# A change to a kernel

A Trainium2 kernel in raw Bass. Each change is traced through the code before it is run; then its result is given, and at the end why.

## The inputs

From the reference program:

~~~python
D_MODEL = 1024
BATCH = 1
SEQ = 1024
DEPTH = 1
DEC_BATCH = 8
DEC_SEQ = 1
PAST_LEN = 2048
PAGE_SIZE = 128
HEAD_DIM = 64
N_HEADS = D_MODEL // HEAD_DIM
NSA_HEADS = N_HEADS // 2
RET_HEADS = N_HEADS - NSA_HEADS
KV_GROUPS = 2
HPG = NSA_HEADS // KV_GROUPS
CMP_BLK = 32
CMP_STRIDE = 16
CMP_HID = 4 * HEAD_DIM
SEL_BLK = 64
SEL_TOPN = 16
WINDOW = 512
Q_BLK = 128
RET_CHUNK = 128
D_FF = ((8 * D_MODEL + 3 * 256 - 1) // (3 * 256)) * 256
NSA_W = NSA_HEADS * HEAD_DIM
KV_W = KV_GROUPS * HEAD_DIM
GATE_W = NSA_HEADS * 3
RET_W = RET_HEADS * HEAD_DIM
IN_COLS = NSA_W + 6 * KV_W + GATE_W + 4 * RET_W
SPLITS = [NSA_W, NSA_W + 6 * KV_W, NSA_W + 6 * KV_W + GATE_W,
          NSA_W + 6 * KV_W + GATE_W + RET_W, NSA_W + 6 * KV_W + GATE_W + 2 * RET_W,
          NSA_W + 6 * KV_W + GATE_W + 3 * RET_W]
ROPE_THETA = 10000.0
RMS_EPS = 1e-6
kernel_name = 'hybrid_nsa_retention_decode_step'
_drawn_inputs = setup_inputs
def setup_inputs(seed: int = 0) -> dict:
    key = jax.random.key(seed)
    ks = jax.random.split(key, 24)
    n_pages = PAST_LEN // PAGE_SIZE
    n_pool = (DEC_BATCH * n_pages * 5) // 4
    wbuf = min(WINDOW, PAST_LEN)
    f32 = jnp.float32
    def nrm(k, shape, s=1.0):
        return jax.random.normal(k, shape, f32) * s
    page_table = jax.random.permutation(ks[5], n_pool)[: DEC_BATCH * n_pages].reshape(DEC_BATCH, n_pages).astype(jnp.int32)
    return {
        'x_prompt': nrm(ks[0], (BATCH, SEQ, D_MODEL)),
        'x_sample': nrm(ks[1], (DEC_BATCH, DEC_SEQ, D_MODEL)),
        'cache_kv': nrm(ks[2], (DEPTH, n_pool, PAGE_SIZE, 4, KV_GROUPS, HEAD_DIM)),
        'cache_win': nrm(ks[3], (DEPTH, DEC_BATCH, wbuf, 2, KV_GROUPS, HEAD_DIM)),
        'state_ret': nrm(ks[4], (DEPTH, DEC_BATCH, RET_HEADS, HEAD_DIM, HEAD_DIM)),
        'page_table': page_table,
        'ln1': 1.0 + nrm(ks[6], (DEPTH, D_MODEL), 0.02),
        'w_in': nrm(ks[7], (DEPTH, D_MODEL, IN_COLS), D_MODEL ** -0.5),
        'cmp_pos_k': nrm(ks[8], (DEPTH, CMP_BLK, HEAD_DIM), 0.1),
        'cmp_w1_k': nrm(ks[9], (DEPTH, CMP_BLK * HEAD_DIM, CMP_HID), (CMP_BLK * HEAD_DIM) ** -0.5),
        'cmp_w2_k': nrm(ks[10], (DEPTH, CMP_HID, HEAD_DIM), CMP_HID ** -0.5),
        'cmp_pos_v': nrm(ks[11], (DEPTH, CMP_BLK, HEAD_DIM), 0.1),
        'cmp_w1_v': nrm(ks[12], (DEPTH, CMP_BLK * HEAD_DIM, CMP_HID), (CMP_BLK * HEAD_DIM) ** -0.5),
        'cmp_w2_v': nrm(ks[13], (DEPTH, CMP_HID, HEAD_DIM), CMP_HID ** -0.5),
        'w_out': nrm(ks[14], (DEPTH, D_MODEL, D_MODEL), D_MODEL ** -0.5),
        'ln2': 1.0 + nrm(ks[15], (DEPTH, D_MODEL), 0.02),
        'w_gate': nrm(ks[16], (DEPTH, D_MODEL, D_FF), D_MODEL ** -0.5),
        'w_up': nrm(ks[17], (DEPTH, D_MODEL, D_FF), D_MODEL ** -0.5),
        'w_down': nrm(ks[18], (DEPTH, D_FF, D_MODEL), D_FF ** -0.5),
        'ln_f': 1.0 + nrm(ks[19], (D_MODEL,), 0.02),
    }
def setup_inputs(seed=0):
    import zlib
    import numpy as np
    out = dict(_drawn_inputs(seed))
    spreads = {}
    factors = {'cmp_pos_k': 24.172, 'cmp_pos_v': 2.735, 'ln2': 4.082, 'ln_f': 8.03}
    for name, (base, spread) in spreads.items():
        noise = np.random.default_rng([zlib.crc32(name.encode()), seed]).standard_normal(out[name].shape)
        drawn = base * np.exp(spread * noise) if base else spread * noise
        out[name] = __import__('jax').numpy.asarray(drawn.astype(out[name].dtype))
    for name, factor in factors.items():
        out[name] = (out[name] * factor).astype(out[name].dtype)
    return out
~~~

## The kernel

This version passes the check below. Parts that the changes do not touch are left out, as marked.

~~~python
from contextlib import ExitStack
import concourse.bass as bass
import numpy as np
from concourse import mybir
F32 = mybir.dt.float32
F32R = mybir.dt.float32r
BF16 = mybir.dt.bfloat16
I32 = mybir.dt.int32
ALU = mybir.AluOpType
ACT = mybir.ActivationFunctionType
AX = mybir.AxisListType
P = 128
DM = 1024
KT = DM // P
SEQ = 1024
NB_SEQ = 8
# ... lines 17 to 19 left out
HD = 64
NT = 9
TP = SEQ // P
TOK = SEQ + NB_SEQ
# ... lines 24 to 28 left out
CH = 16
HCH = CH // 2
NEG = -1e30
NSEL = 33
NRANK = 30
# ... lines 34 to 41 left out
NRAW = 5
NSLOT = 6
FP = 8
PARTS = [(0, 8), (8, 7), (15, 7)]
CORE = P + DM + 256 + 8 * TOK + NSLOT * DM
# ... lines 47 to 53 stand in the diff
    lg = np.log((1.0 - 2.0 ** (-5.0 - np.arange(8, dtype=np.float32))).astype(np.float32)).astype(np.float64)
# ... lines 55 to 81 left out
NCONST = constants().shape[1]
N_EARLY = CONST["causal"][0] - P
N_LATE = CONST["kdec"][0]
# ... lines 85 to 88 left out
        self.nc, self.ctx, self.by_name, self.own_counts = nc, ctx, {}, {}
# ... lines 90 to 93 left out
    def wait(self, engine, name, value):
        if value > 0:
            engine.wait_ge(self[name], value)
# ... lines 97 to 101 left out
        self.engine, self.sem, self.counts, self.name = engine, s[name], s.own_counts, name
    def after(self, instruction):
        self.counts[self.name] = self.counts.get(self.name, 0) + 1
        instruction.then_inc(self.sem, 1)
        self.engine.wait_ge(self.sem, self.counts[self.name])
class Room:
    def __init__(self, arena, start):
        self.arena, self.at = arena, start
    def __call__(self, n):
        v = self.arena[:, self.at:self.at + n]
        self.at += n
        assert self.at <= self.arena.shape[1], self.at
        return v
def rows(t):
    return P if t < TP else NB_SEQ
def place_core(nc, ctx):
    core = ctx.enter_context(nc.sbuf_tensor("core", [P, CORE], F32))
    m = Named()
    m.banks = ctx.enter_context(nc.psum_tensor("banks", [P, 8, 512], F32))
    room = Room(core, 0)
    m.ident = room(P)
    m.lnb = room(DM)
    m.small = room(256)
    m.mixT = room(8 * TOK).rearrange("p (k t) -> p k t", k=8)
# ... lines 126 to 128 left out
def place_constants(m, cst, start):
    def const_of(name):
        at, n = CONST[name]
        return cst[:, at - start:at - start + n] if start <= at and at + n <= start + cst.shape[1] else None
    m.cst = cst
    m.kdec, m.gchunk, m.gone = const_of("kdec"), const_of("gchunk"), const_of("gone")
    m.causal, m.edge, m.group = const_of("causal"), const_of("edge"), const_of("group")
    if const_of("rope") is not None:
        m.rope = const_of("rope").rearrange("p (t s d) -> p t s d", t=NT, s=3)
    if const_of("dec") is not None:
        m.dec = const_of("dec").rearrange("p (h i) -> p h i", h=8)
        m.qdec = const_of("qdec").rearrange("p (h i) -> p h i", h=4)
    if const_of("cmp") is not None:
        m.cmp_mask = const_of("cmp").rearrange("p (t n) -> p t n", t=TP)
        m.tie = const_of("tie").rearrange("p (j i) -> p j i", j=NRANK)
def place_hidden(nc, ctx, m):
    halves = ctx.enter_context(nc.sbuf_tensor("hidden", [P, 16 * TOK + 16 * 512], F32R))
    room = Room(halves, 0)
# ... lines 147 to 164 left out
    room = Room(ctx.enter_context(nc.sbuf_tensor("kept", [P, KEPT], F32,
                                                 side="right")), 0)
    m.qbd = room(64).rearrange("p (b r) -> p b r", b=8)
    m.vsel = room(SEQ).rearrange("p (t n) -> p t n", t=TP)
    m.vwin = room(SEQ).rearrange("p (t n) -> p t n", t=TP)
    m.gates = room(NT * GW).rearrange("p (t n) -> p t n", t=NT)
    m.ksnew = room(8)
    m.gs = room(24).rearrange("p (b n) -> p b n", b=8)
    m.vcbP = room(128)
# ... lines 174 to 177 left out
def place_keys(nc, ctx, m):
    n = CONST["rope"][1]
    a = Room(ctx.enter_context(nc.sbuf_tensor("keys", [P, n + 4 * 512], F32, side="right")), 0)
# ... lines 181 to 183 left out
    room = Room(ctx.enter_context(nc.sbuf_tensor("turned_rows", [P, 6 * SEQ], F32, side="right")), 0)
# ... lines 185 to 202 stand in the diff
    m.w2twice = b(256).rearrange("p (m n) -> p m n", m=2)
# ... lines 204 to 221 left out
    m.kstage = [[m.pool[:, 2048 * a + 1024 * g:2048 * a + 1024 * g + 1024] for g in range(2)] for a in range(2)]
# ... lines 223 to 240 stand in the diff
    m.h2T = [room(8 * TOK).rearrange("p (k t) -> p k t", k=8) for _ in range(2)]
    start = room.at
    m.aT = [room(FP * TOK).rearrange("p (f t) -> p f t", f=FP) for _ in range(2)]
# ... lines 244 to 246 left out
    m.mix = [[x.rearrange("p (k t) -> p k t", k=8) for x in pair] for pair in m.wring]
    m.xr, m.dh = m.slot[2:4], m.slot[4:6]
    late = Room(halves, 0)
# ... lines 250 to 258 left out
def turns(n):
# ... lines 260 to 264 left out
    return sum(turns(k) for k in range(n))
def ret_before(n):
    return sum(is_ret(k) for k in range(n))
# ... lines 268 to 275 left out
    return sum(8 if isinstance(kind, tuple) else 2 for kind in CHUNKS[:ch + 1])
def stored_before(n):
    return sum(stored(k) for k in range(n % NRAW, n, NRAW))
def vkeep_before(n):
    return sum(1 for k in range(n) if CHUNKS[k // NT] in ("kv", "win") and k % NT < TP)
# ... lines 281 to 287 left out
        done = pe.matmul(out, left[a], right[b], start=(first and i == 0), stop=(last and i == 2))
    return done
def round_to_hi(act, hi, x):
    return act.activation(hi, x, ACT.Copy)
def rest_to_lo(engine, lo, x, hi):
    return engine.tensor_tensor(lo, x, hi.bitcast(F32), ALU.subtract)
# ... lines 294 to 298 left out
def stage_project(nc, s, m, io, first, end):
    wait = s.wait
# ... lines 301 to 308 left out
        main, rest = m.wstage[ch >= 4]
        return main[:, 512 * k:512 * k + WIDTH[ch]] if k < KT - 1 else rest[:, 0:WIDTH[ch]]
    with nc.Block() as block:
# ... lines 312 to 478 left out
        def _(dve):
# ... lines 480 to 508 left out
            for n in steps:
# ... lines 510 to 572 left out
                if here(k) and is_ret(k):
# ... lines 574 to 576 left out
                    for h2 in range(2):
# ... lines 578 to 581 left out
                        else:
                            last = dve.scalar_tensor_tensor(out=m.state[hp][at, :], in0=m.state[hp][at, :],
# ... lines 584 to 676 left out
TURNS = turn_uses()
# ... lines 678 to 683 stand in the diff
    wait = s.wait
    NPG = PAST // PAGE
    CMP, SEL, WINC = slice(0, 127), slice(127, 2176), slice(2176, 2688)
    SR = m.SR[0:8, :]
    bst = m.bst[0:8, :]
    NR = NB_SEQ * 8
# ... lines 690 to 692 left out
    ro, rk8, prod, qs = (m.rsm[0:NR, HD * j:HD * j + HD] for j in range(4))
# ... lines 694 to 698 left out
    with nc.Block() as block:
        @block.sync
        def _(sp):
            sp.dma_start(m.pages[0:1, :], io.table).then_inc(s["pages_in"], 16)
            for x, done in enumerate(("b_w_first", "b_w_in0")):
                dst, src = (w.rearrange("p (a k) n -> p a k n", a=4)[:, :, 2 * x:2 * x + 2, :] for w in (m.w1[0], io.w1[0]))
                for a in range(4):
                    sp.dma_start(dst[:, a, :, :], src[:, a, :, :]).then_inc(s[done], 16)
# ... lines 707 to 740 left out
            for step in STEPS_B:
                if step == 0:
                    load_blocks(1)
                    sp.dma_start(S0, io.state_in).then_inc(s["r_state_in"], 16)
                    sp.dma_start(m.cst, io.const[:, N_LATE:]).then_inc(s["const_in"], 16)
# ... lines 746 to 762 left out
            for what in range(2):
                for g in range(2):
# ... lines 765 to 770 stand in the diff
                page = [pool.value_load(m.pages[0:1, x:x + 1], min_val=0, max_val=NPOOL - 1)
# ... lines 772 to 799 left out
            pool.wait_ge(s["const_in"], 48)
# ... lines 801 to 806 stand in the diff
                pe.wait_ge(s[f"b_w_in{kv}"], 48 if kv else 128)
# ... lines 808 to 891 left out
            def values(q):
                pe.wait_ge(s["b_scaled"], q)
                wait(pe, "b_vc_kept", q + 2 if q + 1 <= NB_SEQ else q + 1)
                for i in range(21):
                    last = pe.transpose(m.banks[:, 5, 8 * i:8 * i + 8], SR[:, P * i:P * i + P], m.ident[0:8, 0:8])
                last.then_inc(s["pt_done"], 1)
                if q + 1 <= NB_SEQ:
                    first_keys(q + 1)
                pe.wait_ge(s["pt_kept"], q)
                pe.wait_ge(s["values_in"], 16 * NPG * q)
                pe.wait_ge(s["last_values_in"], 32 * q)
                for i in range(21):
                    v = m.vcb[q % 2] if i == 0 else m.selv[:, (i - 1) // HCH, (i - 1) % HCH, :] if i <= CH else m.winv[:, i - 1 - CH, :]
                    last = pe.matmul(m.banks[0:8, 4, 0:128], m.PT[:, 8 * i:8 * i + 8], v, start=(i == 0), stop=(i == 20))
                last.then_inc(s["pv_done"], 1)
# ... lines 907 to 959 left out
        def _(act):
# ... lines 961 to 976 left out
            def keep_turned(q, kv, parts=range(4)):
                nch = chunks_of(q)
                if 2 * q + kv:
                    act.wait_ge(s["b_hidden"], 2 * q + kv)
                for i in parts:
                    u = TURN_AT["kv"[kv], q, i]
                    act.wait_ge(s["b_turned"], u + 1)
                    act.activation(m.XT.rearrange("p (h j) g c -> p j h g c", h=2)[:, i, :, :, 0:nch],
                                   m.banks[:, u % 2, :].rearrange("p (g c h) -> p h g c", g=2, h=2)[:, :, :, 0:nch],
                                   ACT.Copy).then_inc(s["b_kept_act"], 1)
            def gelu(q, kv):
                nb = chunks_of(q) - 1
                act.wait_ge(s["b_hidden"], 2 * q + kv + 1)
                wait(act, "b_vc", q)
                for mt in range(2):
                    act.activation(m.G[kv][:, mt, 0:2 * nb], m.banks[:, 2 + mt, 0:2 * nb], ACT.Gelu_apprx_tanh,
                                   bias=m.cbias[:, 2 * mt + kv:2 * mt + kv + 1]).then_inc(s["b_gelu"], 1)
            keep_turned(0, 0)
            for hp in range(4):
                act.wait_ge(s["r_sums"], hp + 1)
                act.activation(m.rst[:, 16 * hp:16 * hp + 16], m.rst[:, 16 * hp:16 * hp + 16], ACT.Sqrt,
                               bias=m.small[:, 64:65], scale=1.0 / HD).then_inc(s["r_rms"], 1)
            for step in STEPS_B:
                q = step - 2
                if 1 <= q <= NB_SEQ:
                    act.wait_ge(s["b_win_max"], q)
                    act.activation(SR[:, WINC], SR[:, WINC], ACT.Exp, bias=bst[:, 3:4],
# ... lines 1004 to 1009 stand in the diff
                if step == 0:
# ... lines 1011 to 1016 left out
                if 1 <= q <= NB_SEQ:
# ... lines 1018 to 1026 left out
                    act.activation(SR[:, CMP], SR[:, CMP], ACT.Exp, bias=bst[:, 0:1],
                                   accum_out=bst[:, 1:2]).then_inc(s["b_cmp_exp"], 1)
                q = step
                if q in SEQS_B:
# ... lines 1031 to 1045 left out
                    if q:
                        act.activation(kc[:, 127:128], m.ksnew[:, q - 1:q], ACT.Copy)
                        act.activation(kc[:, 0:nb], m.banks[:, 4, 0:nb], ACT.Copy).then_inc(s["b_kc_kept"], 1)
                    else:
                        act.wait_ge(s["b_cleared"], 2)
                        turned = m.banks[:, 4, 0:128].rearrange("p (g n) -> p g n", g=2)[:, :, 0:nb]
                        round_to_hi(act, m.kcbP[:, :, 0, 0:nb], turned)
                        act.activation(m.kcb[0].rearrange("p (g n) -> p g n", g=2)[:, :, 0:nb], turned, ACT.Copy
                                       ).then_inc(s["b_kc_kept"], 1)
# ... lines 1055 to 1060 stand in the diff
            own.after(dve.memset(m.blkm[0:8, :], 0.0))
            dve.memset(m.kcbP.bitcast(F32), 0.0).then_inc(s["b_cleared"], 1)
            dve.memset(m.vcbP, 0.0).then_inc(s["b_cleared"], 1)
            for hp in range(4):
                o, sums = m.oall[hp], m.rst[:, 16 * hp:16 * hp + 16]
# ... lines 1066 to 1069 left out
            for hp in range(4):
                heads_o, sums = m.oall[hp].rearrange("p t (h d) -> p (t h) d", h=2), m.rst[:, 16 * hp:16 * hp + 16]
# ... lines 1072 to 1074 left out
                dve.tensor_tensor(m.oall[hp], m.oall[hp], m.gall[hp], ALU.mult).then_inc(s["r_gated"], 1)
# ... lines 1076 to 1100 left out
            def inverse(total, gate, out):
                own.after(dve.tensor_scalar(total, total, 1e-30, None, ALU.max))
                own.after(dve.reciprocal(total, total))
                if gate is not None:
                    own.after(dve.tensor_tensor(out, total, gate, ALU.mult))
# ... lines 1106 to 1119 left out
            for step in STEPS_B:
                q = step - 2
                if 1 <= q <= NB_SEQ:
# ... lines 1123 to 1127 left out
                    dve.tensor_scalar(SR[:, SEL], SR[:, SEL], bst[:, 8:9], None, ALU.mult).then_inc(s["b_scaled"], 1)
                    dve.wait_ge(s["pt_done"], q)
                    wait(dve, "pv_done", q - 1)
# ... lines 1131 to 1139 stand in the diff
                    keep_keys(q, range(0 if q == 1 else 2, 5))
                    dve.wait_ge(s["sc_kept"], 6 * (q - 1) + 1)
                    dve.tensor_reduce(bst[:, 0:1], SR[:, CMP], AX.X, ALU.max, negate=True).then_inc(s["b_cmp_max"], 1)
                    dve.wait_ge(s["sc_kept"], 6 * q)
                    dve.tensor_reduce(bst[:, 3:4], SR[:, WINC], AX.X, ALU.max, negate=True).then_inc(s["b_win_max"], 1)
                    dve.wait_ge(s["b_cmp_exp"], q)
                    inverse(bst[:, 1:2], None, None)
                    dve.tensor_scalar(m.pcn[0:8, 0:127], SR[:, CMP], bst[:, 1:2], None, ALU.mult).then_inc(s["b_pc"], 1)
# ... lines 1148 to 1157 left out
                    other = imp.unsqueeze(1).broadcast_to((8, NRANK, NRANK))
# ... lines 1159 to 1166 left out
                    for half in range(2):
                        keys = SR[:, 128 + 1024 * half:1152 + 1024 * half].rearrange("p (t b c) -> p t b c", t=HCH, c=8)
                        added = dve.tensor_tensor(
                            keys, keys, m.blkm[0:8, 16 * half:16 * half + 16].unsqueeze(1).unsqueeze(3).broadcast_to(keys.shape),
# ... lines 1171 to 1225 stand in the diff
        for g in range(2):
            at = 256 * g + HD * k
            sp.dma_start(slot[HD * g:HD * g + HD, :], io.w_out[at:at + HD, :]).then_inc(s[name], 16)
    else:
# ... lines 1230 to 1242 stand in the diff
        edge = [(0, P, "edge")] if br == 2 and t >= 4 else []
# ... lines 1244 to 1283 stand in the diff
                                             start=(v == 0), stop=(v == 1 and not mask))
                        if mask:
                            add = {"cmp": m.cmpb16[:, t, :], "causal": m.causalb, "edge": m.edgeb}[mask]
# ... lines 1287 to 1437 stand in the diff
    if what == 0:
# ... lines 1439 to 1444 left out
def stage_mix_out(nc, s, m, io):
    wait = s.wait
    with nc.Block() as block:
        @block.sync
        def _(sp):
# ... lines 1450 to 1452 left out
            for i in range(NT + 1):
                if i < NT:
# ... lines 1455 to 1460 left out
                    sp.dma_start(m.xr[i % 2][0:rows(i), :], src).then_inc(s[f"d_x{i % 2}"], 16)
# ... lines 1462 to 1565 left out
    wait = s.wait
# ... lines 1567 to 1756 left out
def build(nc, x_prompt, x_sample, cache_kv, cache_win, state_ret, page_table, ln1, w_in, cmp_pos_k, cmp_w1_k,
          cmp_w2_k, cmp_pos_v, cmp_w1_v, cmp_w2_v, w_out, ln2, w_gate, w_up, w_down, ln_f, const,
          y_prompt, y_sample, kv_prompt, kv_sample, win_prompt, win_sample, ret_prompt, ret_sample):
    io = Named()
    io.xp, io.xs = x_prompt[0], x_sample.rearrange("b s d -> (b s) d")
    io.const, io.ln1, io.ln2, io.ln_f = const, ln1, ln2, ln_f
    io.w_in = w_in[0].rearrange("(k p) n -> p k n", p=P)
    io.pool = cache_kv[0].rearrange("n (c t) s g d -> n c t (s g d)", t=HCH)
    io.kvp = kv_prompt[0, 0].rearrange("t s g d -> t (s g d)")
    io.kvs = kv_sample[0].rearrange("b t s g d -> (b t) (s g d)")
    io.winp = win_prompt[0, 0].rearrange("t s g d -> t (s g d)")
    io.cwin = cache_win[0].rearrange("b t s g d -> b t (s g d)")
    io.wins = win_sample[0].rearrange("b t s g d -> b t (s g d)")
    io.retp = ret_prompt[0, 0].rearrange("(a h) d e -> a (h d) e", h=2)
    io.state_in = state_ret[0].rearrange("b h d e -> (b h) (d e)")
    io.state_out = ret_sample[0].rearrange("b h d e -> (b h) (d e)")
    io.table = page_table.rearrange("b n -> (b n)").rearrange("(a n) -> a n", a=1)
    io.w1 = [w[0].rearrange("(k p) n -> p k n", p=P) for w in (cmp_w1_k, cmp_w1_v)]
    io.w2 = [w[0].rearrange("(m p) n -> p m n", p=P) for w in (cmp_w2_k, cmp_w2_v)]
    io.pos = [w[0].rearrange("(k t) d -> (t d) k", t=2) for w in (cmp_pos_k, cmp_pos_v)]
    io.w_out = w_out[0]
    io.w_gate, io.w_up = (w[0].rearrange("(k p) n -> p k n", p=P) for w in (w_gate, w_up))
    io.w_down = w_down[0].rearrange("(f p) n -> p f n", p=P)
    io.yp, io.ys = y_prompt[0], y_sample.rearrange("b s d -> (b s) d")
    io.mid = nc.dram_tensor("mid", (TOK, DM), F32).ap()
    io.gate_rows = nc.dram_tensor("gate_rows", (NB_SEQ, GW), F32).ap()
    io.ret_rows = nc.dram_tensor("ret_rows", (NB_SEQ, 8, 4, HD), F32).ap()
    io.turned_keys = nc.dram_tensor("turned_keys", (2, P, SEQ), F32).ap()
    io.turned_queries = nc.dram_tensor("turned_queries", (4, P, SEQ), F32).ap()
    io.ret_out = nc.dram_tensor("ret_out", (NB_SEQ, 512), F32).ap()
    with ExitStack() as ctx:
        s = Semaphores(nc, ctx)
        m = place_core(nc, ctx)
        with ExitStack() as kept:
            with ExitStack() as hidden:
# ... lines 1792 to 1796 left out
                with ExitStack() as part:
                    place_keys(nc, part, m)
                    stage_project(nc, s, m, io, 4, NCH)
# ... lines 1800 to 1808 stand in the diff
        stage_feed_forward(nc, s, m, io)
# ... lines 1810 to 1825 left out
~~~

## The check

Each version is built for the chip and then run in the instruction-level simulator with its race detector on. The run must end, and the outputs must be finite and agree with the reference within bounds. A version can fail by a data race, a semaphore race, a deadlock, NaN or inf, wrong values, a read of memory that it has not written, or a refusal by the build. The simulator fills memory that was never written with NaN and refuses most reads of bytes that still belong to an earlier tile.

## Change 1, to the kernel above

~~~diff
--- before.py
+++ after.py
@@ -47,7 +47,8 @@
 MASKS = 3 * P // 2 + TP * 32
 KEPT = 2 * SEQ + 64 + NT * GW + 8 + 24 + 128 + MASKS
 CMPK = 4 * 64
-PAIRS_C = 8 * SEQ + 2 * SEQ
+VALUES = 2 * TP * 256 + 256
+PAIRS_C = 8 * SEQ + 2 * SEQ + 3 * 2 * 512 + VALUES
 WORDS = CORE + 2 * 8 * TOK + 2 * FP * TOK + 4 * DM
 CONST = {}
 def constants():
@@ -185,18 +186,18 @@
     m.qT = room(4 * SEQ).rearrange("p (h t) -> p h t", h=4)
     m.kselT, m.kwinT = room(SEQ), room(SEQ)
 def place_mixer(nc, ctx, m):
-    arena = ctx.enter_context(nc.sbuf_tensor("arena", [P, WORDS - CORE - KEPT - CMPK], F32))
-    room = Room(arena, 0)
-    place_constants(m, room(NCONST - N_LATE), N_LATE)
-    after_const = room.at
-    b = Room(arena, after_const)
-    w1v = b(4096)
-    m.cmpg = b(4096).rearrange("p (v g t d) -> p v g t d", v=2, g=2, t=CH)
+    m.rest = ctx.enter_context(nc.sbuf_tensor("arena", [P, WORDS - CORE - KEPT - CMPK - PAIRS_C], F32))
+    b = Room(m.rest, 0)
+    m.XT = b(2048).rearrange("p (j g c) -> p j g c", j=8, g=2)
+    place_constants(m, b(NCONST - N_LATE), N_LATE)
+    with nc.sbuf_tensor("blocks", [P, PAIRS_C], F32) as blocks:
+        e = Room(blocks, 0)
+    w1v = e(4096)
+    m.cmpg = e(4096).rearrange("p (v g t d) -> p v g t d", v=2, g=2, t=CH)
+    w1k = e(4096)
     sel = b(4096)
     m.selk, m.selv = (sel[:, 2048 * i:2048 * i + 2048].rearrange("p (h t n) -> p h t n", h=2, t=HCH) for i in range(2))
-    w1k = b(4096)
     m.w1 = [w.rearrange("p (k n) -> p k n", k=16) for w in (w1k, w1v)]
-    m.XT = b(2048).rearrange("p (j g c) -> p j g c", j=8, g=2)
     scores = b(2048 + 2688)
     m.kselb, m.SR = scores[:, 0:2048], scores[:, 2048:]
     m.w2 = [b(128).rearrange("p (m n) -> p m n", m=2) for _ in range(2)]
@@ -223,18 +224,18 @@
     m.S0, m.S2, m.rsq = scores[:, 0:4096], sel, sel[:, 0:1024]
     m.rsm = m.pool[:, 4096 + 512:4096 + 1024]
     m.R4 = m.kwb[:, 0:256].rearrange("p (j e) -> p j e", j=4)
-def place_attention(nc, ctx, m):
+def place_pairs(nc, ctx, m):
     room = Room(ctx.enter_context(nc.sbuf_tensor("pairs", [P, PAIRS_C], F32R)), 0)
     m.keys = [[[room(SEQ) for _ in range(2)] for _ in range(2)] for _ in range(2)]
     m.qs = [room(SEQ).rearrange("p (g h t) -> p g h t", g=2, h=4) for _ in range(2)]
-    c = Room(ctx.enter_context(nc.sbuf_tensor("softmax", [P, WORDS - CORE - KEPT - CMPK - PAIRS_C], F32)), 0)
-    m.prob = [c(1024) for _ in range(4)]
+    m.vp = [room(TP * 256).rearrange("p (t g v d) -> p t g v d", t=TP, g=2, v=2) for _ in range(2)]
+    m.vcp = room(256).rearrange("p (g v d) -> p g v d", g=2, v=2)
+    m.pts = [[room(512) for _ in range(2)] for _ in range(3)]
+    c = Room(m.rest, 0)
     m.qstage = [c(SEQ).rearrange("p (g h t) -> p g h t", g=2, h=4) for _ in range(2)]
-    m.pts = [c(512) for _ in range(3)]
-    m.oraw = [c(24 * HD).rearrange("p (u d) -> p u d", u=24) for _ in range(2)]
-    m.osum = c(512)
-    m.sums, m.rsc, m.nmax = [c(24), c(24)], c(24), c(8)
-    m.kstage = [[m.pool[:, 2048 * a + 1024 * g:2048 * a + 1024 * g + 1024] for g in range(2)] for a in range(2)]
+    m.prob = [c(1024) for _ in range(12)]
+    m.ohalf = [c(512) for _ in range(2)]
+    m.sums, m.share, m.nmax = [c(24), c(24)], [c(24), c(24)], c(8)
 def place_feed_forward(nc, ctx, m):
     halves = ctx.enter_context(nc.sbuf_tensor("halves", [P, WORDS - CORE], F32R))
     room = Room(halves, 0)
@@ -678,6 +679,21 @@
 TURN_AT = {u: i for i, u in enumerate(TURNS)}
 def kept_by(count, dve):
     return sum((u[0] == "s") == dve for u in TURNS[:count])
+def load_queries(sp, s, m, io, t):
+    for g in range(2):
+        src = io.turned_queries[:, HD * g:HD * g + HD, P * t:P * t + P].rearrange("h d t -> d h t")
+        for half in range(2):
+            sp.dma_start(m.qstage[t % 2][HD * half:HD * half + HD, g, :, :], src).then_inc(s[f"c_q_in{t % 2}"], 16)
+def queries_lo(pool, s, m, t):
+    pool.wait_ge(s["c_q_hi"], t + 1)
+    low = slice(HD, P)
+    rest_to_lo(pool, m.qs[t % 2][low], m.qstage[t % 2][low], m.qs[t % 2][low]).then_inc(s["c_queries"], 1)
+    pool.wait_ge(s["c_queries"], t + 1)
+def value_halves(m, what):
+    if what < 2:
+        x = (m.vsel, m.vwin)[what].rearrange("p t (g d) -> p t g d", g=2)
+        return x, m.vp[what][:, :, :, 0, :], m.vp[what][:, :, :, 1, :]
+    return m.vcbP[0:64, :].rearrange("p (g d) -> p g d", g=2), m.vcp[0:64, :, 0, :], m.vcp[0:64, :, 1, :]
 def stored_masks(m):
     return (m.identb, m.ident), (m.cmpb16, m.cmp_mask), (m.causalb, m.causal), (m.edgeb, m.edge)
 def stage_sequences(nc, s, m, io):
@@ -765,6 +781,9 @@
                     for half in range(2):
                         sp.dma_start(m.kstage[what][g][HD * half:HD * half + HD, :],
                                      io.turned_keys[what, HD * g:HD * g + HD, :]).then_inc(s["c_keys_in"], 16)
+            sp.wait_ge(s["b_hidden"], 2 * (NB_SEQ + 1))
+            for t in range(2):
+                load_queries(sp, s, m, io, t)
         @block.gpsimd
         def _(pool):
             def load_values(q):
@@ -801,6 +820,13 @@
             for b16, f32 in stored_masks(m):
                 pool.tensor_copy(b16, f32).then_inc(s["c_masks"], 1)
             pool.wait_ge(s["c_masks"], 4)
+            queries_lo(pool, s, m, 0)
+            for what in range(3):
+                x, hi, lo = value_halves(m, what)
+                pool.wait_ge(s["c_values_hi"], what + 1)
+                rest_to_lo(pool, lo, x, hi).then_inc(s["c_values_lo"], 1)
+            pool.wait_ge(s["c_values_lo"], 3)
+            queries_lo(pool, s, m, 1)
         @block.tensor
         def _(pe):
             def position_bias(kv):
@@ -1004,6 +1030,11 @@
                                    accum_out=bst[:, 4:5]).then_inc(s["b_win_exp"], 1)
                     if step == NB_SEQ + 2:
                         keep_retention()
+                        act.wait_ge(s["b_hidden"], 2 * (NB_SEQ + 1))
+                        act.wait_ge(s["c_keys_in"], 128)
+                        for g in range(2):
+                            for what in range(2):
+                                round_to_hi(act, m.keys[what][g][0], m.kstage[what][g]).then_inc(s["c_keys_hi"], 1)
                     act.wait_ge(s["b_sel_max"], q)
                     act.activation(SR[:, SEL], SR[:, SEL], ACT.Exp, bias=bst[:, 5:6],
                                    accum_out=bst[:, 6:7]).then_inc(s["b_sel_exp"], 1)
@@ -1055,6 +1086,12 @@
                     act.wait_ge(s["b_vc"], q + 1)
                     wait(act, "pv_done", q - 2)
                     act.activation(vc[0:nb, :], m.banks[0:nb, 5, 0:128], ACT.Copy).then_inc(s["b_vc_kept"], 1)
+            for t in range(2):
+                act.wait_ge(s[f"c_q_in{t}"], 64)
+                round_to_hi(act, m.qs[t], m.qstage[t]).then_inc(s["c_q_hi"], 1)
+                for what in range(2 if t == 0 else 1):
+                    x, hi, _ = value_halves(m, what if t == 0 else 2)
+                    round_to_hi(act, hi, x).then_inc(s["c_values_hi"], 1)
         @block.vector
         def _(dve):
             own = Links(dve, s, "own_dve")
@@ -1131,9 +1168,15 @@
                     dve.tensor_copy(m.PT, m.banks[:, 5, 0:168]).then_inc(s["pt_kept"], 1)
                     if q + 1 <= NB_SEQ:
                         keep_keys(q + 1, range(2))
+                    else:
+                        for i, (g, what) in enumerate(((0, 0), (0, 1), (1, 0))):
+                            dve.wait_ge(s["c_keys_hi"], i + 1)
+                            rest_to_lo(dve, m.keys[what][g][1], m.kstage[what][g], m.keys[what][g][0]).then_inc(s["c_keys_lo"], 1)
                     dve.wait_ge(s["pv_done"], q)
                     dve.tensor_copy(m.osm[0:8, :], m.banks[0:8, 4, 0:128]).then_inc(s["o_kept"], 1)
                     if step - 1 > NB_SEQ:
+                        dve.wait_ge(s["c_keys_hi"], 4)
+                        rest_to_lo(dve, m.keys[1][1][1], m.kstage[1][1], m.keys[1][1][0]).then_inc(s["c_keys_lo"], 1)
                         keep_output(q)
                 q = step - 1
                 if 1 <= q <= NB_SEQ:
@@ -1171,55 +1214,36 @@
                             ALU.add)
                     own.after(added)
                     dve.tensor_reduce(bst[:, 5:6], SR[:, SEL], AX.X, ALU.max, negate=True).then_inc(s["b_sel_max"], 1)
-UNITS = [(t, hh, g, br) for t in range(TP) for hh in range(4) for g in range(2) for br in range(3)]
+UNITS = [(t, g, br, hh) for t in range(TP) for g in range(2) for br in range(3) for hh in range(4)]
 PER_TILE = 24
-AHEAD = 3
-BANK_C = [4, 0, 2]
-OBLK = 8
+AHEAD = 8
+QUADS = len(UNITS) // 4
 def key_tiles(u):
-    t, _, _, br = UNITS[u]
+    t, _, br, _ = UNITS[u]
     return 1 if br == 0 else t + 1 if br == 1 else min(t, 4) + 1
 def attention_events():
-    turn, events = [], [("S", u) for u in range(AHEAD)]
-    def add(what):
-        turn.append(what)
-        events.append(("T", len(turn) - 1))
-    def values(upto):
-        while done[0] < upto:
-            i = done[0]
-            if turn[i][0] != "mix":
-                u, first, n = turn[i]
-                if u % OBLK == 0 and u and first == 0 and i == upto - 1 and not last_call:
-                    return
-                events.append(("V", i))
-                if u % PER_TILE == PER_TILE - 1 and first + n == key_tiles(u):
-                    events.append(("E", UNITS[u][0]))
-            done[0] += 1
-    done, last_call = [0], []
-    for u in range(len(UNITS)):
-        for first in range(0, key_tiles(u), 4):
-            add((u, first, min(4, key_tiles(u) - first)))
-            if first == 0 and u + AHEAD < len(UNITS):
-                events.append(("S", u + AHEAD))
-            values(len(turn) - 1)
-        if u % PER_TILE == 3 and u > PER_TILE:
-            events.append(("F", UNITS[u][0] - 1))
-        if u % PER_TILE == 6 and u > PER_TILE:
-            add(("mix", UNITS[u][0] - 1))
-            values(len(turn) - 1)
-    last_call.append(True)
-    values(len(turn))
-    events.append(("F", TP - 1))
-    turn.append(("mix", TP - 1))
-    events.append(("T", len(turn) - 1))
-    return turn, events
+    turns, events, ahead = [], [("S", u) for u in range(AHEAD)], AHEAD
+    def values(i):
+        k, x, n = turns[i]
+        events.append(("V", i))
+        if k % 3 == 2 and x == n - 1:
+            events.append(("O", k // 3))
+    for k in range(QUADS):
+        n = key_tiles(4 * k)
+        for x in range(n):
+            turns.append((k, x, n))
+            events.append(("T", len(turns) - 1))
+            if len(turns) > 2:
+                values(len(turns) - 3)
+            while ahead < min(len(UNITS), AHEAD + 4 * k + -(-4 * (x + 1) // n)):
+                events.append(("S", ahead))
+                ahead += 1
+    values(len(turns) - 2)
+    values(len(turns) - 1)
+    return turns, events
 TURNS_C, EVENTS_C = attention_events()
-def on_dve(i):
-    return TURNS_C[i][0] != "mix" and i % 2 == 0
-def copied_before(i, dve):
-    return sum(on_dve(k) == dve for k in range(i))
-def values_before(i):
-    return sum(TURNS_C[k][0] != "mix" for k in range(i))
+def turned_by(k):
+    return sum(quad < k for quad, _, _ in TURNS_C)
 def load_w_out(sp, s, m, io, k):
     slot, name = m.slot[k % NSLOT], f"wo_in{k % NSLOT}"
     if k < 4:
@@ -1230,13 +1254,13 @@
         sp.dma_start(slot, io.w_out[P * k:P * k + P, :]).then_inc(s[name], 16)
 def stage_attention(nc, s, m, io):
     wait = s.wait
-    def scores_of(u, n):
-        b = BANK_C[UNITS[u][3]]
-        return m.banks[:, b:min(b + 2, 5), :].rearrange("p a n -> p (a n)")[:, 0:n]
+    def scores_of(u):
+        b = 2 * (u % 2)
+        return m.banks[:, b:b + 2, :].rearrange("p a n -> p (a n)")[:, 0:width(u)]
     def width(u):
-        return 64 if UNITS[u][3] == 0 else P * key_tiles(u)
+        return 64 if UNITS[u][2] == 0 else P * key_tiles(u)
     def pieces(u):
-        t, _, _, br = UNITS[u]
+        t, _, br, _ = UNITS[u]
         n = width(u)
         if br == 0:
             return [(0, n, "cmp")]
@@ -1244,40 +1268,27 @@
         lo = P * len(edge)
         return edge + [(x, min(512 * (x // 512 + 1), n - P), None) for x in ([lo] if lo < n - P else []) +
                        [y for y in (512,) if lo < y < n - P]] + [(n - P, n, "causal")]
-    def ends_block(i):
-        u, first, n = TURNS_C[i]
-        return u % OBLK == OBLK - 1 and first + n == key_tiles(u)
+    def rows_of(g):
+        return slice(HD * g, HD * g + HD), slice(HD - HD * g, P - HD * g)
     with nc.Block() as block:
         @block.sync
         def _(sp):
-            def load_queries(t):
-                for g in range(2):
-                    src = io.turned_queries[:, HD * g:HD * g + HD, P * t:P * t + P].rearrange("h d t -> d h t")
-                    for half in range(2):
-                        sp.dma_start(m.qstage[t % 2][HD * half:HD * half + HD, g, :, :], src
-                                     ).then_inc(s[f"c_q_in{t % 2}"], 16)
-            for t in range(2):
-                load_queries(t)
-            sp.wait_ge(s["c_keys_lo"], 4)
             for k in range(NSLOT):
                 load_w_out(sp, s, m, io, k)
             for t in range(2, TP):
                 sp.wait_ge(s["c_queries"], t - 1)
-                load_queries(t)
+                load_queries(sp, s, m, io, t)
             sp.dma_start(m.lnb, io.ln2[0:1, :].to_broadcast((P, DM))).then_inc(s["ln_in"], 16)
         @block.tensor
         def _(pe):
-            pe.wait_ge(s["c_masks"], 4)
             for what, i in EVENTS_C:
                 if what == "S":
-                    t, hh, g, br = UNITS[i]
+                    t, g, br, hh = UNITS[i]
                     pe.wait_ge(s["c_queries"], t + 1)
-                    if t == 0 and hh == 0 and br:
-                        pe.wait_ge(s["c_keys_lo"], 2 * g + br)
-                    wait(pe, "c_exp", i - 2)
+                    wait(pe, "c_exp", i - 1)
                     first = P * (t + 1) - width(i) if br == 2 else 0
                     pair = [m.kcbP[:, g, v, :] if br == 0 else m.keys[br - 1][g][v] for v in range(2)]
-                    out = scores_of(i, width(i))
+                    out = scores_of(i)
                     for lo, hi, mask in pieces(i):
                         for v in range(2):
                             last = pe.matmul(out[:, lo:hi], m.qs[t % 2][:, g, hh, :], pair[v][:, first + lo:first + hi],
@@ -1287,151 +1298,140 @@
                             last = pe.matmul(out[:, lo:hi], m.identb, add, start=False, stop=True)
                     last.then_inc(s["c_scores"], 1)
                 elif what == "T":
-                    wait(pe, "c_kept_dve", copied_before(i - 1, True))
-                    wait(pe, "c_kept_act", copied_before(i - 1, False))
-                    if TURNS_C[i][0] == "mix":
-                        pe.wait_ge(s["c_osum"], TURNS_C[i][1] + 1)
-                        for x in range(4):
-                            last = pe.transpose(m.banks[:, 5 + i % 2, P * x:P * x + P], m.osum[:, P * x:P * x + P], m.ident)
-                    else:
-                        u, first, n = TURNS_C[i]
-                        w = min(P, width(u))
-                        pe.wait_ge(s["c_exp"], u + 1)
-                        for x in range(n):
-                            last = pe.transpose(m.banks[0:w, 5 + i % 2, P * x:P * x + P],
-                                                m.prob[u % 4][:, P * (first + x):P * (first + x) + w], m.ident)
+                    k, x, n = TURNS_C[i]
+                    w = min(P, width(4 * k))
+                    wait(pe, "c_lo", i - 2)
+                    pe.wait_ge(s["c_shared"], 4 * k + 4)
+                    for hh in range(4):
+                        last = pe.transpose(m.banks[0:w, 4 + i % 3, P * hh:P * hh + P],
+                                            m.prob[(4 * k + hh) % 12][:, P * x:P * x + w], m.ident)
                     last.then_inc(s["c_turned"], 1)
                 elif what == "V":
-                    u, first, n = TURNS_C[i]
-                    t, hh, g, br = UNITS[u]
-                    w = min(P, width(u))
-                    wait(pe, "c_okept", u // OBLK)
-                    wait(pe, "c_kept_dve" if on_dve(i) else "c_kept_act", copied_before(i + 1, on_dve(i)))
-                    for x in range(n):
-                        k = first + x + (t + 1 - key_tiles(u) if br == 2 else 0)
-                        v = m.vcbP if br == 0 else m.vsel[:, k, :] if br == 1 else m.vwin[:, k, :]
-                        last = pe.matmul(m.banks[:, 7, HD * (u % 8):HD * (u % 8) + HD],
-                                         m.pts[i % 3][0:w, P * x:P * x + P], v[0:w, 64 * g:64 * g + 64],
-                                         start=(first + x == 0), stop=(first + x == key_tiles(u) - 1))
+                    k, x, n = TURNS_C[i]
+                    t, g, br, _ = UNITS[4 * k]
+                    w = min(P, width(4 * k))
+                    at = x + (t + 1 - n if br == 2 else 0)
+                    v = m.vcp[0:w, g] if br == 0 else m.vp[br - 1][:, at, g]
+                    pe.wait_ge(s["c_lo"], i + 1)
+                    if br == 0:
+                        wait(pe, "c_out_act", k // 3)
+                        wait(pe, "c_out_dve", k // 3)
+                    for half in range(2):
+                        last = pe.matmul(m.banks[:, 7, :], v.rearrange("p v d -> p (v d)"), m.pts[i % 3][half][0:w, :],
+                                         start=(br == 0 and half == 0), stop=(br == 2 and x == n - 1 and half == 1))
                     last.then_inc(s["c_pv"], 1)
         @block.scalar
         def _(act):
             def queries_hi(t):
                 act.wait_ge(s[f"c_q_in{t % 2}"], 64 * (t // 2 + 1))
-                wait(act, "c_scores", PER_TILE * (t - 1))
+                act.wait_ge(s["c_scores"], PER_TILE * (t - 1))
                 round_to_hi(act, m.qs[t % 2], m.qstage[t % 2]).then_inc(s["c_q_hi"], 1)
-            queries_hi(0)
-            act.wait_ge(s["c_keys_in"], 128)
-            for g in range(2):
-                for what in range(2):
-                    round_to_hi(act, m.keys[what][g][0], m.kstage[what][g]).then_inc(s["c_keys_hi"], 1)
-            queries_hi(1)
-            order = list(EVENTS_C)
-            for x, (what, i) in enumerate(EVENTS_C):
-                if what == "V" and ends_block(i) and order[x - 1][0] == "S":
-                    order[x - 1], order[x] = order[x], order[x - 1]
-            for what, i in order:
+            def exponent(u):
+                t, n = UNITS[u][0], width(u)
+                act.wait_ge(s["c_max"], u + 1)
+                wait(act, "c_turned", turned_by(u // 4 - 2))
+                wait(act, "c_inverted", PER_TILE // 4 * (t - 1))
+                act.activation(m.prob[u % 12][:, 0:n], scores_of(u), ACT.Exp, bias=m.nmax[:, u % 8:u % 8 + 1],
+                               accum_out=m.sums[t % 2][:, u % PER_TILE:u % PER_TILE + 1]).then_inc(s["c_exp"], 1)
+            for what, i in EVENTS_C:
                 if what == "S":
+                    if i:
+                        exponent(i - 1)
                     t = i // PER_TILE + 1
                     if i % PER_TILE == 4 and 2 <= t < TP:
                         queries_hi(t)
-                    act.wait_ge(s["c_max"], i + 1)
-                    if i >= 4:
-                        act.wait_ge(s["c_turned"], 1 + max(k for k, x in enumerate(TURNS_C) if x[0] == i - 4))
-                    wait(act, "c_inverted", UNITS[i][0] - 1)
-                    act.activation(m.prob[i % 4][:, 0:width(i)], scores_of(i, width(i)), ACT.Exp,
-                                   bias=m.nmax[:, i % 8:i % 8 + 1],
-                                   accum_out=m.sums[UNITS[i][0] % 2][:, i % PER_TILE:i % PER_TILE + 1]
-                                   ).then_inc(s["c_exp"], 1)
-                elif what == "T" and not on_dve(i):
+                    if i == len(UNITS) - 1:
+                        exponent(i)
+                elif what == "T":
+                    w = min(P, width(4 * TURNS_C[i][0]))
                     act.wait_ge(s["c_turned"], i + 1)
-                    if TURNS_C[i][0] == "mix":
-                        t = TURNS_C[i][1]
-                        act.activation(m.mixT[:, 0:4, P * t:P * t + P],
-                                       m.banks[:, 5 + i % 2, :].rearrange("p (h t) -> p h t", h=4), ACT.Copy
-                                       ).then_inc(s["c_kept_act"], 1)
-                    else:
-                        u, first, n = TURNS_C[i]
-                        w = min(P, width(u))
-                        wait(act, "c_pv", values_before(i - 2))
-                        act.activation(m.pts[i % 3][0:w, 0:P * n], m.banks[0:w, 5 + i % 2, 0:P * n], ACT.Copy
-                                       ).then_inc(s["c_kept_act"], 1)
-                elif what == "V" and ends_block(i):
-                    b, per = TURNS_C[i][0] // OBLK, PER_TILE // OBLK
-                    act.wait_ge(s["c_pv"], values_before(i + 1))
-                    wait(act, "c_osum", b // per - 1)
-                    act.activation(m.oraw[b // per % 2][:, OBLK * (b % per):OBLK * (b % per) + OBLK, :],
-                                   m.banks[:, 7, :].rearrange("p (u d) -> p u d", u=OBLK),
-                                   ACT.Copy).then_inc(s["c_okept"], 1)
+                    wait(act, "c_pv", i - 2)
+                    round_to_hi(act, m.pts[i % 3][0][0:w, :], m.banks[0:w, 4 + i % 3, :]).then_inc(s["c_hi"], 1)
+                elif what == "O":
+                    act.wait_ge(s["c_pv"], turned_by(3 * i + 3))
+                    wait(act, "c_out", i - 1)
+                    own, other = rows_of(i % 2)
+                    act.activation(m.ohalf[i % 2][own, :], m.banks[other, 7, :], ACT.Copy).then_inc(s["c_out_act"], 1)
         @block.gpsimd
         def _(pool):
-            def queries_lo(t):
-                pool.wait_ge(s["c_q_hi"], t + 1)
-                low = slice(HD, P)
-                rest_to_lo(pool, m.qs[t % 2][low], m.qstage[t % 2][low], m.qs[t % 2][low]).then_inc(s["c_queries"], 1)
-            queries_lo(0)
-            pool.wait_ge(s["c_queries"], 1)
-            queries_lo(1)
-            for t in range(TP - 1):
-                if t:
-                    pool.wait_ge(s["c_weighted"], t)
-                    queries_lo(t + 1)
-                pool.wait_ge(s["c_queries"], t + 2)
-                pool.wait_ge(s["c_inverted"], t + 1)
-                pool.wait_ge(s["c_okept"], PER_TILE // OBLK * (t + 1))
-                pool.tensor_tensor(m.oraw[t % 2], m.oraw[t % 2], m.rsc.unsqueeze(2).broadcast_to((P, PER_TILE, HD)), ALU.mult
-                                   ).then_inc(s["c_weighted"], 1)
+            def weigh(k):
+                t, g, br, _ = UNITS[4 * k]
+                pool.wait_ge(s["c_inverted"], k + 1)
+                for hh in range(4):
+                    u, gate = 4 * k + hh, 12 * g + 3 * hh + br
+                    p = m.prob[u % 12][:, 0:width(u)]
+                    pool.tensor_scalar(p, p, m.share[t % 2][:, u % PER_TILE:u % PER_TILE + 1],
+                                       m.gates[:, t, gate:gate + 1], ALU.mult, ALU.mult).then_inc(s["c_shared"], 1)
+            for what, i in EVENTS_C:
+                if what == "S":
+                    if i % 4 == 1 and i >= 5:
+                        weigh((i - 5) // 4)
+                    t = i // PER_TILE + 1
+                    if i % PER_TILE == 6 and 2 <= t < TP:
+                        pool.wait_ge(s["c_shared"], 4 * ((i - 1) // 4))
+                        queries_lo(pool, s, m, t)
+                    if i == len(UNITS) - 1:
+                        weigh(QUADS - 1)
+                elif what == "O":
+                    t, g = divmod(i, 2)
+                    own, _ = rows_of(g)
+                    pool.wait_ge(s["c_out_act"], i + 1)
+                    pool.wait_ge(s["c_out_dve"], i + 1)
+                    pool.wait_ge(s["c_shared"], 12 * i + 12)
+                    out = m.mixT[own, 0:4, P * t:P * t + P]
+                    pool.tensor_tensor(out, out, m.ohalf[g][own, :].rearrange("p (h t) -> p h t", h=4), ALU.add
+                                       ).then_inc(s["c_out"], 1)
+                    pool.wait_ge(s["c_out"], i + 1)
         @block.vector
         def _(dve):
             own = Links(dve, s, "own_dve")
-            for g in range(2):
-                for what in range(2):
-                    dve.wait_ge(s["c_keys_hi"], 2 * g + what + 1)
-                    rest_to_lo(dve, m.keys[what][g][1], m.kstage[what][g], m.keys[what][g][0]).then_inc(s["c_keys_lo"], 1)
+            late = []
+            def peak(u):
+                t, _, br, _ = UNITS[u]
+                peak = m.nmax[:, u % 8:u % 8 + 1]
+                dve.wait_ge(s["c_scores"], u + 1)
+                wait(dve, "c_exp", u - 7)
+                if br == 0 and t == 0:
+                    own.after(dve.tensor_reduce(peak, scores_of(u), AX.X, ALU.max, negate=True))
+                    dve.tensor_scalar(peak, peak, -0.1 * NEG, None, ALU.min).then_inc(s["c_max"], 1)
+                else:
+                    dve.tensor_reduce(peak, scores_of(u), AX.X, ALU.max, negate=True).then_inc(s["c_max"], 1)
+            def inverse(k):
+                t, _, br, _ = UNITS[4 * k]
+                at = 4 * k % PER_TILE
+                sums, share = m.sums[t % 2][:, at:at + 4], m.share[t % 2][:, at:at + 4]
+                dve.wait_ge(s["c_exp"], 4 * k + 4)
+                wait(dve, "c_shared", PER_TILE * (t - 1))
+                if br == 0:
+                    own.after(dve.tensor_scalar(sums, sums, 1e-30, None, ALU.max))
+                dve.reciprocal(share, sums).then_inc(s["c_inverted"], 1)
+            def low_halves():
+                for i in late:
+                    w = min(P, width(4 * TURNS_C[i][0]))
+                    hi, lo = (x[0:w, :] for x in m.pts[i % 3])
+                    dve.wait_ge(s["c_hi"], i + 1)
+                    rest_to_lo(dve, lo, m.banks[0:w, 4 + i % 3, :], hi).then_inc(s["c_lo"], 1)
+                late.clear()
             for what, i in EVENTS_C:
                 if what == "S":
-                    t, hh, g, br = UNITS[i]
-                    n = width(i)
-                    out = scores_of(i, n)
-                    dve.wait_ge(s["c_scores"], i + 1)
-                    peak = m.nmax[:, i % 8:i % 8 + 1]
-                    wait(dve, "c_exp", i - 7)
-                    if br == 0 and t == 0:
-                        own.after(dve.tensor_reduce(peak, out, AX.X, ALU.max, negate=True))
-                        dve.tensor_scalar(peak, peak, -0.1 * NEG, None, ALU.min).then_inc(s["c_max"], 1)
-                    else:
-                        dve.tensor_reduce(peak, out, AX.X, ALU.max, negate=True).then_inc(s["c_max"], 1)
-                elif what == "T" and on_dve(i):
-                    u, first, n = TURNS_C[i]
-                    w = min(P, width(u))
-                    dve.wait_ge(s["c_turned"], i + 1)
-                    wait(dve, "c_pv", values_before(i - 2))
-                    dve.tensor_copy(m.pts[i % 3][0:w, 0:P * n], m.banks[0:w, 5 + i % 2, 0:P * n]
-                                    ).then_inc(s["c_kept_dve"], 1)
-                elif what == "E":
-                    t, sums = i, m.sums[i % 2]
-                    dve.wait_ge(s["c_exp"], PER_TILE * (t + 1))
-                    wait(dve, "c_weighted", t)
-                    own.after(dve.tensor_scalar(sums, sums, 1e-30, None, ALU.max))
-                    own.after(dve.reciprocal(m.rsc, sums))
-                    dve.tensor_tensor(m.rsc.rearrange("p (h g r) -> p h g r", h=4, g=2),
-                                      m.rsc.rearrange("p (h g r) -> p h g r", h=4, g=2),
-                                      m.gates[:, t, :].rearrange("p (g h r) -> p h g r", g=2, h=4), ALU.mult
-                                      ).then_inc(s["c_inverted"], 1)
-                elif what == "F":
-                    t = i
-                    if t < TP - 1:
-                        dve.wait_ge(s["c_weighted"], t + 1)
-                    else:
-                        dve.wait_ge(s["c_inverted"], TP)
-                        dve.wait_ge(s["c_okept"], PER_TILE // OBLK * TP)
-                        own.after(dve.tensor_tensor(m.oraw[t % 2], m.oraw[t % 2],
-                                                    m.rsc.unsqueeze(2).broadcast_to((P, PER_TILE, HD)), ALU.mult))
-                    if t:
-                        dve.wait_ge(s["c_turned"], 1 + [x[0:2] for x in TURNS_C].index(("mix", t - 1)))
-                    dve.tensor_reduce(m.osum.rearrange("p (a d) -> p a d", d=HD),
-                                      m.oraw[t % 2].rearrange("p (a r) d -> p a d r", r=3), AX.X, ALU.add
-                                      ).then_inc(s["c_osum"], 1)
+                    if i % 4 == 1 and i >= 5:
+                        inverse((i - 5) // 4)
+                    peak(i)
+                    low_halves()
+                    if i == len(UNITS) - 1:
+                        inverse(QUADS - 1)
+                elif what == "T":
+                    low_halves()
+                    late.append(i)
+                elif what == "V":
+                    if i >= len(TURNS_C) - 2:
+                        low_halves()
+                elif what == "O":
+                    t, g = divmod(i, 2)
+                    at, _ = rows_of(g)
+                    dve.wait_ge(s["c_pv"], turned_by(3 * i + 3))
+                    dve.tensor_copy(m.mixT[at, 0:4, P * t:P * t + P],
+                                    m.banks[at, 7, :].rearrange("p (h t) -> p h t", h=4)).then_inc(s["c_out_dve"], 1)
 def load_ffn_weights(sp, s, m, io, phase, g, r, first=0):
     part, what = divmod(phase, 2)
     f0, nf = PARTS[part]
@@ -1800,9 +1800,8 @@
             s.retire(PROJECT_ONLY)
             with ExitStack() as part:
                 place_mixer(nc, part, m)
+                place_pairs(nc, part, m)
                 stage_sequences(nc, s, m, io)
-            with ExitStack() as part:
-                place_attention(nc, part, m)
                 stage_attention(nc, s, m, io)
         place_feed_forward(nc, ctx, m)
         stage_mix_out(nc, s, m, io)
~~~

### Trace

1. Hunks in order.
- `PAIRS_C` grows by `3*2*512` and `VALUES`.
- `place_mixer`: the arena becomes `m.rest`. `w1v`, `cmpg` and `w1k` move to "blocks", which is released at once; `XT` moves to offset 0.
- `place_pairs`: adds `vp`, `vcp` and hi/lo `pts`. `qstage`, 12 `prob`, `ohalf`, `sums`, `share` and `nmax` lie over `m.rest`.
- New helpers: `load_queries`, `queries_lo`, `value_halves`.
- `stage_sequences`: loads and splits queries 0 and 1, the keys and the values at its end (`c_q_in*`, `c_q_hi`, `c_queries`, `c_keys_hi/lo`, `c_values_hi/lo`).
- `UNITS`, `AHEAD` and `attention_events` are rebuilt around quads of four heads.
- `stage_attention` is rewritten: scores in banks 0-3, turns in 4-6, output in 7; semaphores `c_shared`, `c_hi`, `c_lo`, `c_out*`.
- `build`: both placements now precede both stages.

2. Sizes. `PAIRS_C` = 10240 + 3072 + 4352 = 17664. `place_pairs` takes keys 8192, qs 2048, vp 4096, vcp 256 and pts 3072, which is 17664 exactly. With WORDS - CORE = 37120, KEPT = 2936 and CMPK = 256, `m.rest` has 16264 words. The softmax part takes 2048 + 12288 + 1024 + 96 + 8 = 15464, so it fits. The mixer's own total in `m.rest` cannot be formed, because constant widths and lines 204 to 221 are left out.

3. Does "pairs" overwrite live weights? "blocks" is released before "pairs" is taken, so printed code puts both at one place: w1v 0-4095, cmpg 4096-8191, w1k 8192-12287. Keys cover 0-8191, qs 8192-10239, and `vp[0]` 10240-12287. The first key write follows `act.wait_ge(s["b_hidden"], 2 * (NB_SEQ + 1))`, and 18 is the last (q, kv) count, since `gelu(8,1)` waits for 18. The PE's cmpg transposes precede the last of its hidden products. The qs and `vp` writes follow `c_q_in0` ≥ 64, whose DMAs SP issues after the same `b_hidden` 18. The aliasing closes through that value.

4. `qstage` at 0-2047 of `m.rest` covers `XT` exactly. SP waits for `b_hidden` 18 before `load_queries`, so the last reader of `XT` has finished. The `prob` buffers cover constants and scores, but are first written in the next Block.

5. Counts at the stage end. `c_keys_in` gets 2*2*2 DMAs, so 128 is the full count; each `c_q_in` gets 4 DMAs, so 64 is full, and a later load waits for `64 * (t // 2 + 1)`. ACT increments `c_values_hi` for 0 and 1 after query 0 and for 2 after query 1. Pool waits 1, 2, 3, then `c_values_lo` 3, then `queries_lo(1)`. No cycle: ACT never waits on Pool there.

6. Could the early key split hang step 10? ACT waits for `c_keys_in` after `keep_retention()`. DVE waits for `c_keys_hi` after `pt_done` 8 and before `keep_output(8)`. If SP's key loads waited for something DVE does later, this would close a cycle. The waits before those loads lie in lines 707 to 740 and 746 to 762, left out; no printed line shows such a dependence.

7. Removed waits. PE no longer waits for `c_masks` or `c_keys_lo`, and SP drops `c_keys_lo` 4 before `load_w_out`. All these producers now run in the preceding Block. Pool ends with waits on `c_masks`, `c_values_lo` and `c_queries`. DVE's last key remainder has only its place before `keep_output` and the Block boundary. The old last mix copy likewise had no consumer wait inside its own stage, but that alone is no proof; the boundary's strength is not printed.

8. First trips of the events: S0-S7, T0, S8-S11, T1, S12-S15, T2, V0, S16-S19. T0 needs `c_shared` 4. That is `weigh(0)` at S5, needing `inverse(0)` at S5, needing `c_exp` 4; `exponent(3)` runs at ACT's S4. Every S named precedes T0. In general quad k's T follows S up to 4k+7, while `weigh(k)` sits at S(4k+5).

9. `prob` has 12 slots. `exponent(u)` waits for `turned_by(u//4 - 2)`, all turns through quad u//4-3, which is the quad holding u-12. During quad k the events S(8+4k)..S(11+4k) cause exponents up to 10+4k, needing turns through k-1, already issued. Middle trip: u = 28 waits on quads through 4, which holds slot 28%12 = 4's earlier unit 16.

10. Scores: banks `2 * (u % 2)` onward, width at most 1024. S(i) waits `c_exp` i-1, so unit i-2 was read. `nmax` has 8 slots, and `peak(u)` waits `c_exp` u-7, freeing u-8.

11. Turn banks `4 + i % 3`: T(i) waits `c_lo` i-2, so turn i-3's remainder is read; the remainder waits `c_hi`, so ACT and DVE do not overlap on the bank. `pts[i%3]` is rewritten after `c_pv` i-2, meaning V(i-3) finished. DVE delays a remainder until the next S or T; V(i) comes after T(i+2), so it is flushed. The last two are flushed by `if i >= len(TURNS_C) - 2`.

12. Bank 7: `start` is set only at br 0, half 0, and br 0 always has one tile. Groups do not interleave, so the has_written clearing that the Trainium skill's PSUM page describes hits no open sum. The next group waits for `c_out_act` and `c_out_dve` at k//3. ACT reads `other` and DVE reads `at`, opposite 64-row halves; the same page says different quadrants of a bank do not collide.

13. Values. lhsT is (v d), so rows 0-63 hold hi values and 64-127 lo; two products add both halves of the probabilities, and Pool adds the row halves. The result lands in `mixT[64g+d, hh, token]`, which is the layout of the old transpose of `osum`. Gate index `12 * g + 3 * hh + br` agrees with the old `(g h r)`. Masked rows in tile 0 give p = 0 and share 1e30, hence 0.

14. Reuse of `sums`, `share` and `ohalf`: `exponent` waits `c_inverted` 6(t-1), `inverse` waits `c_shared` 24(t-1), ACT waits `c_out` i-1. Each frees the user two back.

15. Queries: at S28 ACT waits `c_scores` 24 before refilling `qs[0]`; Pool's half comes at S30, and S48 needs it. SP reloads `qstage[0]` after `c_queries` 1.

16. Last trips: S191 falls in quad 45. ACT then does exponents 190 and 191, DVE `inverse(47)`, Pool `weigh(47)`, before T of quad 47. `exponent(191)` needs quads through 44 turned, which is met.

17. Legality: Pool touches only SBUF. DVE's remainder has one PSUM input. Pool's final add has both inputs starting in one quadrant. The two pointer scalars share F32.

18. Forecast: a pass. The riskiest new access is the write of keys and values over `w1` and `cmpg`; `b_hidden` 18 closes it. What remains open is the unseen space total, the unseen waits of the key loads and the strength of the Block boundary.

Verdict before the run: it passes the check (chance of passing: 77 in 100).

### Result

The version passed the check.

## Why change 1 passed

A near version failed with a data race:

~~~text
RaceCondition: Serialization hazard (Pool instruction with Q7 core 0 reading SBUF partitions 64-79 then Pool instruction with Q7 core 4 reading SBUF partitions 64-79): the earlier instruction is Pool instruction #268 and engine Pool is only synchronized with Pool instructions through #267 when the current instruction issues; two Q7 cores both reading, or both writing, the same 16 SBUF partitions at the same time can corrupt data and hang the Pool engine (seen on trn2 hardware). Make the Pool engine wait for the earlier instruction's completion before it issues the current one.
Earlier instruction:
[cut]
~~~

From that version to this one:

~~~diff
--- before.py
+++ after.py
@@ -687,8 +687,7 @@
 def queries_lo(pool, s, m, t):
     pool.wait_ge(s["c_q_hi"], t + 1)
-    if t:
-        pool.wait_ge(s["c_queries"], t)
     low = slice(HD, P)
     rest_to_lo(pool, m.qs[t % 2][low], m.qstage[t % 2][low], m.qs[t % 2][low]).then_inc(s["c_queries"], 1)
+    pool.wait_ge(s["c_queries"], t + 1)
 def value_halves(m, what):
     if what < 2:
@@ -827,4 +826,5 @@
                 pool.wait_ge(s["c_values_hi"], what + 1)
                 rest_to_lo(pool, lo, x, hi).then_inc(s["c_values_lo"], 1)
+            pool.wait_ge(s["c_values_lo"], 3)
             queries_lo(pool, s, m, 1)
         @block.tensor
@@ -1369,4 +1369,5 @@
                     t = i // PER_TILE + 1
                     if i % PER_TILE == 6 and 2 <= t < TP:
+                        pool.wait_ge(s["c_shared"], 4 * ((i - 1) // 4))
                         queries_lo(pool, s, m, t)
                     if i == len(UNITS) - 1:
@@ -1377,8 +1378,9 @@
                     pool.wait_ge(s["c_out_act"], i + 1)
                     pool.wait_ge(s["c_out_dve"], i + 1)
-                    wait(pool, "c_out", i)
+                    pool.wait_ge(s["c_shared"], 12 * i + 12)
                     out = m.mixT[own, 0:4, P * t:P * t + P]
                     pool.tensor_tensor(out, out, m.ohalf[g][own, :].rearrange("p (h t) -> p h t", h=4), ALU.add
                                        ).then_inc(s["c_out"], 1)
+                    pool.wait_ge(s["c_out"], i + 1)
         @block.vector
         def _(dve):
~~~

The easiest place to break was Pool work that starts at partition 64 next to Pool work on all 128 partitions. The deciding rule is the message's: "two Q7 cores both reading, or both writing, the same 16 SBUF partitions at the same time can corrupt data". Cores are counted from the operand's start partition. The Trainium skill's GPSIMD page supplies the other half: consecutive Pool instructions are no barrier between the cores.

`queries_lo` works on `low = slice(HD, P)`, so core 0 takes partitions 64-79. The remainders of `m.vsel` and `m.vwin` start at 0, so core 4 takes 64-79. In the near version only `c_values_hi`, raised by ACT, stood between them. The message names no source lines; the likely pair is `queries_lo(pool, s, m, 0)` and the first value remainder.

Here `pool.wait_ge(s["c_queries"], t + 1)` follows each split at once. `c_values_lo` 3 and `c_shared` `4 * ((i - 1) // 4)` guard the later splits (28 at S30, after weighings 0 to 6). `pool.wait_ge(s["c_out"], i + 1)` closes each add into `mixT`. Before that add, `c_shared` `12 * i + 12` covers quads to 3i+2. Before the adds that start at partition 64, later weighings already issued are covered through `c_out_act`, because PE waits on their `c_shared` before it issues the matmul that ACT needs.

On a chip. No chip run of this version is shown, and a pass in the simulator leaves that open.

The trace in hindsight. The forecast was right. Two details are misstated, without effect on the verdict. Step 11 says that `if i >= len(TURNS_C) - 2` flushes the last two remainders, but `low_halves()` at the last T already flushes the one before, so only the last turn's remainder is left to it. Step 5 says that a later load waits for `64 * (t // 2 + 1)`, but that wait is ACT's in `queries_hi`; the load itself waits for `c_queries` t - 1. Steps 3, 9, 11 and 12 decided it: the reuse of weights, `prob`, `pts` and bank 7 recounts as written.

The gap is Pool against Pool. Step 5 lists the waits on `c_values_lo` and step 7 those on `c_queries`, but only for cycles and stage ends. Step 17 checks operands and start quadrants, not which Q7 core serves 64-79. The trace therefore never closed the hazard that the near version met.

Step 2 (the mixer's total), step 6 (lines before the key loads) and step 7 (the Block boundary) rested on unprinted matter. The pass settles the first two for this build and, in the simulator, the third.

To carry over. When a change gives Pool instructions different start partitions over shared partitions, map each operand's 16-partition groups to Q7 cores from its start, and where two different cores both read or both write one group, find a wait that covers the earlier Pool instruction's completion, direct or through another engine, or an explicit drain of Pool between the two.
